# Top-k threshold search in the attention projection: counting shared between the Vector and Scalar engines

A Trainium2 kernel in raw Bass, reviewed for correctness before it was run.

## The reference

~~~python
import jax, jax.numpy as jnp
from jax import lax
import numpy as np
D_MODEL = 1024
BATCH = 1
SEQ = 1024
DEPTH = 2
DEC_BATCH = 1
DEC_SEQ = 32
PAST_LEN = 512
CHUNK = 64
N_MIXERS = 2
N_ATT = (DEPTH + N_MIXERS - 1) // N_MIXERS
N_REC = DEPTH // N_MIXERS
EPS = 1e-6
N_HEADS = 8
ATT_WIDTH = D_MODEL
HEAD_DIM = ATT_WIDTH // N_HEADS
N_KV_HEADS = 2
GROUP = N_HEADS // N_KV_HEADS
KV_WIDTH = N_KV_HEADS * HEAD_DIM
IDX_HEADS = 8
IDX_DIM = 128
MAX_SELECT = 256
QBLK = 128
ROPE_THETA = 10000.0
ATT_SCALE = HEAD_DIM ** -0.5
IDX_SCALE = (IDX_HEADS * IDX_DIM) ** -0.5
ATT_IN = 2 * ATT_WIDTH + 2 * KV_WIDTH + IDX_HEADS * IDX_DIM + IDX_DIM + IDX_HEADS
REC_HEADS = 8
REC_DK = 128
REC_DV = D_MODEL // REC_HEADS
REC_KW = REC_HEADS * REC_DK
REC_WIDTH = REC_HEADS * REC_DV
REC_IN = 2 * REC_KW + 2 * REC_WIDTH
kernel_name = 'dsa_hgrn2_streaming_step'
def split_cols(p, sizes):
    out = []
    off = 0
    for s in sizes:
        out.append(p[..., off:off + s])
        off += s
    return out
def rmsnorm(x, w):
    xf = x.astype(jnp.float32)
    y = xf * lax.rsqrt(jnp.mean(xf * xf, axis=-1, keepdims=True) + EPS)
    return (y * w.astype(jnp.float32)).astype(x.dtype)
def rope(x, pos):
    half = x.shape[-1] // 2
    inv = ROPE_THETA ** (-jnp.arange(half, dtype=jnp.float32) / half)
    ang = pos.astype(jnp.float32)[:, None] * inv[None, :]
    cos = jnp.cos(ang)[None, :, None, :]
    sin = jnp.sin(ang)[None, :, None, :]
    xf = x.astype(jnp.float32)
    x1, x2 = xf[..., :half], xf[..., half:]
    return jnp.concatenate([x1 * cos - x2 * sin, x2 * cos + x1 * sin], axis=-1).astype(x.dtype)
def attn_project(hn, w_in, pos):
    B, L, _ = hn.shape
    p = hn @ w_in
    q, k, v, z, qi, ki, wi = split_cols(p, [ATT_WIDTH, KV_WIDTH, KV_WIDTH, ATT_WIDTH, IDX_HEADS * IDX_DIM, IDX_DIM, IDX_HEADS])
    q = rope(q.reshape(B, L, N_HEADS, HEAD_DIM), pos)
    k = rope(k.reshape(B, L, N_KV_HEADS, HEAD_DIM), pos)
    v = v.reshape(B, L, N_KV_HEADS, HEAD_DIM)
    qi = rope(qi.reshape(B, L, IDX_HEADS, IDX_DIM), pos)
    ki = rope(ki.reshape(B, L, 1, IDX_DIM), pos)[:, :, 0]
    return q, k, v, z, qi, ki, wi
def dsa_attend(q, qi, wi, q_pos, k, v, ki, k_pos, n_sel):
    B, T = q.shape[:2]
    f32 = jnp.float32
    idx_logits = jnp.einsum('bthd,bsd->bths', qi.astype(f32), ki.astype(f32))
    score = jnp.einsum('bth,bths->bts', wi.astype(f32) * IDX_SCALE, jax.nn.relu(idx_logits))
    q_chunk = q_pos // CHUNK
    admissible = (k_pos[None, :] // CHUNK) <= q_chunk[:, None]
    score = jnp.where(admissible[None], score, -jnp.inf)
    _, sel = lax.top_k(score, n_sel)
    valid = (k_pos[sel] // CHUNK) <= q_chunk[None, :, None]
    take = jax.vmap(lambda rows, ids: rows[ids])
    k_sel = take(k, sel)
    v_sel = take(v, sel)
    qg = q.reshape(B, T, N_KV_HEADS, GROUP, HEAD_DIM)
    logits = jnp.einsum('btkgd,btskd->btkgs', qg, k_sel).astype(f32) * ATT_SCALE
    logits = jnp.where(valid[:, :, None, None, :], logits, -jnp.inf)
    probs = jax.nn.softmax(logits, axis=-1).astype(v.dtype)
    o = jnp.einsum('btkgs,btskd->btkgd', probs, v_sel)
    return o.reshape(B, T, N_HEADS, HEAD_DIM)
def attn_out(o, z, w_out):
    B, L = o.shape[:2]
    return (o.reshape(B, L, ATT_WIDTH) * jax.nn.silu(z)) @ w_out
def attn_prompt(hn, w_in, w_out):
    B, L, _ = hn.shape
    pos = jnp.arange(L, dtype=jnp.int32)
    q, k, v, z, qi, ki, wi = attn_project(hn, w_in, pos)
    n_sel = min(MAX_SELECT, L // 4)
    def block(b):
        start = b * QBLK
        sl = lambda a: lax.dynamic_slice_in_dim(a, start, QBLK, axis=1)
        qpos = start + jnp.arange(QBLK, dtype=jnp.int32)
        return dsa_attend(sl(q), sl(qi), sl(wi), qpos, k, v, ki, pos, n_sel)
    o = lax.map(block, jnp.arange(L // QBLK, dtype=jnp.int32))
    o = jnp.moveaxis(o, 0, 1).reshape(B, L, N_HEADS, HEAD_DIM)
    return attn_out(o, z, w_out), k, v, ki
def attn_sample(hn, w_in, w_out, ck, cv, cki):
    B, T, _ = hn.shape
    past = ck.shape[1]
    pos = past + jnp.arange(T, dtype=jnp.int32)
    q, k, v, z, qi, ki, wi = attn_project(hn, w_in, pos)
    k_all = jnp.concatenate([ck.astype(k.dtype), k], axis=1)
    v_all = jnp.concatenate([cv.astype(v.dtype), v], axis=1)
    ki_all = jnp.concatenate([cki.astype(ki.dtype), ki], axis=1)
    k_pos = jnp.arange(past + T, dtype=jnp.int32)
    n_sel = min(MAX_SELECT, (past + T) // 4)
    o = dsa_attend(q, qi, wi, pos, k_all, v_all, ki_all, k_pos, n_sel)
    return attn_out(o, z, w_out), k, v, ki
def rec_project(hn, w_in, lb):
    B, L, _ = hn.shape
    p = hn @ w_in
    q, fp, vi, z = split_cols(p, [REC_KW, REC_KW, REC_WIDTH, REC_WIDTH])
    f = lb + (1.0 - lb) * jax.nn.sigmoid(fp.astype(jnp.float32))
    q = jax.nn.silu(q.astype(jnp.float32)).reshape(B, L, REC_HEADS, REC_DK)
    g = jnp.log(f).reshape(B, L, REC_HEADS, REC_DK)
    k = (1.0 - f).reshape(B, L, REC_HEADS, REC_DK)
    v = vi.astype(jnp.float32).reshape(B, L, REC_HEADS, REC_DV)
    return q, k, v, g, z
def rec_chunk(S0, q, k, v, g):
    C = q.shape[1]
    b = jnp.cumsum(g, axis=1)
    causal = jnp.tril(jnp.ones((C, C), dtype=bool))
    diff = jnp.minimum(b[:, :, None] - b[:, None, :], 0.0)
    decay = jnp.where(causal[None, :, :, None, None], jnp.exp(diff), 0.0)
    scores = jnp.einsum('bthk,bshk,btshk->bhts', q, k, decay)
    o = jnp.einsum('bhts,bshv->bthv', scores, v) + jnp.einsum('bthk,bhkv->bthv', q * jnp.exp(b), S0)
    b_last = b[:, -1]
    S = jnp.exp(b_last)[..., None] * S0 + jnp.einsum('bshk,bshv->bhkv', k * jnp.exp(b_last[:, None] - b), v)
    return o, S
def rec_out(o, z, gnorm, w_out, dtype):
    B, L = o.shape[:2]
    o = o * lax.rsqrt(jnp.mean(o * o, axis=-1, keepdims=True) + EPS) * gnorm.astype(jnp.float32)
    o = o.reshape(B, L, REC_WIDTH) * jax.nn.silu(z.astype(jnp.float32))
    return o.astype(dtype) @ w_out
def rec_prompt(hn, w_in, w_out, gnorm, lb):
    B, L, _ = hn.shape
    q, k, v, g, z = rec_project(hn, w_in, lb)
    S0 = jnp.zeros((B, REC_HEADS, REC_DK, REC_DV), jnp.float32)
    n = L // CHUNK
    to_chunks = lambda a: jnp.moveaxis(a.reshape((B, n, CHUNK) + a.shape[2:]), 1, 0)
    def step(S, xs):
        o, S = rec_chunk(S, *xs)
        return S, o
    S, o = lax.scan(step, S0, (to_chunks(q), to_chunks(k), to_chunks(v), to_chunks(g)))
    o = jnp.moveaxis(o, 0, 1).reshape(B, L, REC_HEADS, REC_DV)
    return rec_out(o, z, gnorm, w_out, hn.dtype), S.astype(hn.dtype)
def rec_sample(hn, w_in, w_out, gnorm, lb, S0):
    q, k, v, g, z = rec_project(hn, w_in, lb)
    o, S = rec_chunk(S0.astype(jnp.float32), q, k, v, g)
    return rec_out(o, z, gnorm, w_out, hn.dtype), S.astype(S0.dtype)
def setup_inputs(seed: int = 0) -> dict:
    key = jax.random.key(seed)
    ks = jax.random.split(key, 14)
    nrm = lambda kk, shape, scale: jax.random.normal(kk, shape, jnp.float32) * scale
    return {
        'x_prompt': nrm(ks[0], (BATCH, SEQ, D_MODEL), 1.0),
        'x_sample': nrm(ks[1], (DEC_BATCH, DEC_SEQ, D_MODEL), 1.0),
        'cache_k': nrm(ks[2], (N_ATT, DEC_BATCH, PAST_LEN, N_KV_HEADS, HEAD_DIM), 1.0),
        'cache_v': nrm(ks[3], (N_ATT, DEC_BATCH, PAST_LEN, N_KV_HEADS, HEAD_DIM), 1.0),
        'cache_kidx': nrm(ks[4], (N_ATT, DEC_BATCH, PAST_LEN, IDX_DIM), 1.0),
        'state_rec': nrm(ks[5], (N_REC, DEC_BATCH, REC_HEADS, REC_DK, REC_DV), 0.3),
        'norm_w': 1.0 + nrm(ks[6], (DEPTH, D_MODEL), 0.02),
        'final_norm_w': 1.0 + nrm(ks[7], (D_MODEL,), 0.02),
        'att_w_in': nrm(ks[8], (N_ATT, D_MODEL, ATT_IN), D_MODEL ** -0.5),
        'att_w_out': nrm(ks[9], (N_ATT, ATT_WIDTH, D_MODEL), ATT_WIDTH ** -0.5),
        'rec_w_in': nrm(ks[10], (N_REC, D_MODEL, REC_IN), D_MODEL ** -0.5),
        'rec_w_out': nrm(ks[11], (N_REC, REC_WIDTH, D_MODEL), REC_WIDTH ** -0.5),
        'rec_gnorm_w': 1.0 + nrm(ks[12], (N_REC, REC_HEADS, REC_DV), 0.02),
        'rec_lb_logits': nrm(ks[13], (N_REC, REC_KW), 0.5),
    }
def reference(x_prompt, x_sample, cache_k, cache_v, cache_kidx, state_rec, norm_w, final_norm_w,
              att_w_in, att_w_out, rec_w_in, rec_w_out, rec_gnorm_w, rec_lb_logits):
    p_lb = jax.nn.softmax(rec_lb_logits.astype(jnp.float32), axis=0)
    lb = jnp.cumsum(p_lb, axis=0) - p_lb[0]
    h = x_prompt
    kp, vp, kip, sp = [], [], [], []
    for i in range(DEPTH):
        j = i // N_MIXERS
        hn = rmsnorm(h, norm_w[i])
        if i % N_MIXERS == 0:
            out, k, v, ki = attn_prompt(hn, att_w_in[j], att_w_out[j])
            kp.append(k)
            vp.append(v)
            kip.append(ki)
        else:
            out, s = rec_prompt(hn, rec_w_in[j], rec_w_out[j], rec_gnorm_w[j], lb[j])
            sp.append(s)
        h = h + out
    y_prompt = rmsnorm(h, final_norm_w)
    h = x_sample
    ks_, vs_, kis_, ss_ = [], [], [], []
    for i in range(DEPTH):
        j = i // N_MIXERS
        hn = rmsnorm(h, norm_w[i])
        if i % N_MIXERS == 0:
            out, k, v, ki = attn_sample(hn, att_w_in[j], att_w_out[j], cache_k[j], cache_v[j], cache_kidx[j])
            ks_.append(k)
            vs_.append(v)
            kis_.append(ki)
        else:
            out, s = rec_sample(hn, rec_w_in[j], rec_w_out[j], rec_gnorm_w[j], lb[j], state_rec[j])
            ss_.append(s)
        h = h + out
    y_sample = rmsnorm(h, final_norm_w)
    k_prompt = jnp.stack(kp)
    v_prompt = jnp.stack(vp)
    kidx_prompt = jnp.stack(kip)
    state_rec_prompt = jnp.stack(sp)
    k_sample = jnp.stack(ks_)
    v_sample = jnp.stack(vs_)
    kidx_sample = jnp.stack(kis_)
    state_rec_sample = jnp.stack(ss_)
    return (y_prompt, y_sample, k_prompt, v_prompt, kidx_prompt, state_rec_prompt,
            k_sample, v_sample, kidx_sample, state_rec_sample)
_drawn_inputs = setup_inputs
def setup_inputs(seed=0):
    import zlib
    import numpy as np
    out = dict(_drawn_inputs(seed))
    spreads = {}
    factors = {'state_rec': 7.621, 'final_norm_w': 2.863, 'rec_gnorm_w': 5.538}
    for name, (base, spread) in spreads.items():
        noise = np.random.default_rng([zlib.crc32(name.encode()), seed]).standard_normal(out[name].shape)
        drawn = base * np.exp(spread * noise) if base else spread * noise
        out[name] = __import__('jax').numpy.asarray(drawn.astype(out[name].dtype))
    for name, factor in factors.items():
        out[name] = (out[name] * factor).astype(out[name].dtype)
    return out
~~~

## The kernel before

This version passed the check below.

Parts that the change does not touch are left out, as marked.

~~~python
from contextlib import ExitStack
import numpy as np
import concourse.bass as bass
from concourse import mybir
ALU = mybir.AluOpType
ACT = mybir.ActivationFunctionType
AX = mybir.AxisListType
F32 = mybir.dt.float32
F32R = mybir.dt.float32r
BF16 = mybir.dt.bfloat16
U32 = mybir.dt.uint32
U8 = mybir.dt.uint8
P = 128
D = 1024
KT = D // P
SEQ, DEC, PAST = 1024, 32, 512
T = SEQ + DEC
NT = (T + P - 1) // P
SAMPLE = NT - 1
CW = T // 3
EPS = 1e-6
HEADS, KVH, GROUP, HD = 8, 2, 4, 128
IH = 8
ATT_SCALE = HD ** -0.5
IDX_SCALE = (IH * 128) ** -0.5
SEL_PROMPT, SEL_SAMPLE = 256, (PAST + DEC) // 4
BLK = 64
KEYS_S = PAST + DEC
FAR = -3.0e38
OFF = 1.0e30
Q0, K0, V0, Z0, QI0, KI0, WI0 = 0, 1024, 1280, 1536, 2560, 3584, 3712
WI_TILE = WI0 + IH - P
W_SLOTS = 3
TILES = [KI0, WI_TILE] + [QI0 + P * i for i in range(IH)] + [K0 + P * i for i in range(2 * KVH)]
for _i in range(HEADS):
    TILES += [Z0 + P * _i, Q0 + P * _i]
RH, DK, DV = 8, 128, 128
REC_Q, REC_F, REC_V, REC_Z = range(4)
REC_TILES = [(_part, _head) for _head in range(RH) for _part in (REC_F, REC_Q, REC_V, REC_Z)]
REC_SLOTS = 3
LEVELS = 6
G_FLOOR = 1.0e-19
def rows(t):
    return DEC if t == SAMPLE else P
def span(t):
    return slice(t * P, t * P + rows(t))
def keys(t):
    return KEYS_S if t == SAMPLE else P * (t + 1)
class Space:
# ... lines 50 to 56 left out
BIG = KT * T * 4
def build(nc, io):
    with ExitStack() as ctx:
        def sem(name):
            return ctx.enter_context(nc.semaphore(name))
        ps = [ctx.enter_context(nc.psum_tensor(f"bank{i}", [P, 512], F32)) for i in range(4)]
        wide = ctx.enter_context(nc.psum_tensor("wide", [P, 4, 512], F32))
# ... lines 64 to 70 left out
        S = dict(io=io, sem=sem, ps=ps, wide=wide, ident=ident, columns=columns, half=half, stats=stats,
# ... lines 72 to 84 left out
        S["q_dram"] = nc.dram_tensor("q_rotated", (HEADS, HD, T), F32, kind="Internal").ap()
        S["h_dram"] = nc.dram_tensor("residual", (T, D), F32, kind="Internal").ap()
        S["g_dram"] = nc.dram_tensor("gated", (RH, DV, T), F32, kind="Internal").ap()
# ... lines 88 to 123 left out
        final_out(nc, S)
def split_normed(dve, S, layer, bank, g, t, tr_ready, count, hi_done, lo_done, act_hi_done=None):
    r = rows(t)
    dve.wait_ge(tr_ready, count)
    x = bank.rearrange("p (k q) -> p k q", k=4)[:, :, 0:r]
    w = S["columns"][:, layer, 4 * g:4 * g + 4]
# ... lines 130 to 167 left out
def output_product(pe, S, g_parts, w_parts, t, n, u):
    return product(pe, S["ps"][u % 4][:], [lambda k, x=x: x[:, t % 2, k, :] for x in g_parts],
                   [lambda k, x=x: x[n][:, k, :] for x in w_parts])
def norm_stats_pool(pool, stats, half, t, squares_ready, count, pool_order, rstd_ready):
    r = rows(t)
    pool.wait_ge(squares_ready, count)
    pool.tensor_scalar(stats[0:r, 1, t:t + 1], stats[0:r, 0, t:t + 1], 1.0 / D, EPS, ALU.mult,
                       ALU.add).then_inc(pool_order, 1)
    pool.wait_ge(pool_order, t + 1)
    pool.tensor_tensor(stats[0:r, 2, t:t + 1], stats[0:r, 1, t:t + 1], half[0:r, :],
                       ALU.pow).then_inc(rstd_ready, 1)
def token_rows(io, t):
    if t == SAMPLE:
        return io["x_sample"][0]
    return io["x_prompt"][0, span(t), :]
def cached_keys(score):
    return score[:, 0:PAST // P * 384].rearrange("p (b c) -> p b c", b=PAST // P)
def input_norm(nc, S):
# ... lines 186 to 192 left out
    FIRST_WEIGHT = 3
# ... lines 194 to 199 left out
    with nc.Block() as block:
# ... lines 201 to 221 left out
        def _(act):
# ... lines 223 to 230 left out
            for t in range(NT):
# ... lines 232 to 235 left out
                act.activation(junk[0:r], xin[0:r, t % 3, :], ACT.Square,
                               accum_out=stats[0:r, 0, t:t + 1]).then_inc(squares_ready, 1)
                if t >= 2:
                    upper(t - 2)
# ... lines 240 to 252 left out
        def _(dve):
            def scale(t):
                r = rows(t)
                dve.wait_ge(rstd_ready, t + 1)
# ... lines 257 to 285 left out
def attention_project(nc, S, space):
# ... lines 287 to 298 left out
    for c, col in enumerate(tiles):
# ... lines 300 to 303 left out
        if col == WI_TILE:
            units += [("wi", c, part, None) for part in range(3)]
        elif col == V0:
            units += [("v", c, None, t) for t in range(NT)]
        elif col > V0 and col < Z0:
            continue
        elif Z0 <= col < QI0:
            units += [("gate", c, part, zT[:, (col - Z0) // P]) for part in range(3)]
        elif col < K0:
            units += [("q", c, part, col // P) for part in range(3)]
        else:
            target = kiT[:] if col == KI0 else qiT[:, (col - QI0) // P] if col >= QI0 else kT[:, (col - K0) // P]
            units += [("rope", c, part, target) for part in range(3)]
    N = len(units)
    dves = [u[0] == "rope" for u in units]
    n_act = list(range(N + 1))
    n_dve = [sum(dves[:i]) for i in range(N + 1)]
    n_rope = [sum(u[0] in ("rope", "q") for u in units[:i]) for i in range(N + 1)]
    n_q = [sum(u[0] == "q" for u in units[:i]) for i in range(N + 1)]
    n_score = [sum(u[0] == "score" for u in units[:i]) for i in range(N + 1)]
    last_wi = max(i for i, u in enumerate(units) if u[0] == "wi")
    first_score = next(i for i, u in enumerate(units) if u[0] == "score")
    last_of_tile = {u[1]: i for i, u in enumerate(units) if u[0] != "score"}
    second_v = tiles.index(V0) + 1
    last_of_tile[second_v] = last_of_tile[second_v - 1]
    assert (second_v - 1) % SLOTS + 1 == second_v % SLOTS
    after = {}
    for c in range(SLOTS, len(tiles)):
        after.setdefault(min(last_of_tile[c - SLOTS] + 2, last_of_tile[c - 1]), []).append(c)
    v_last = max(i for i, u in enumerate(units) if u[0] == "v")
    rows_before = {v_last + 4 + 3 * t: t for t in range(NT)}
    def rotated(i):
        kind, c, part, target = units[i]
        return relu[:, n_q[i] % 2, 0:CW] if kind == "q" else target[:, part * CW:(part + 1) * CW]
    const_in, cache_in, raw_in = S["tables_in"], S["cache_in"], S["raw_in"]
    cache_tr, cache_out = sem("cache_tr"), sem("cache_out")
    lo_done, wi_tr, wi_out = S["w_lo_done"], sem("wi_tr"), sem("wi_out")
    q_stored = [sem("q_stored0"), sem("q_stored1")]
    acc_ready = sem("acc_ready")
    act_read, dve_read = sem("act_read"), sem("dve_read")
    sin_done, cos_done, rope_done, ki_s_done = sem("sin_done"), sem("cos_done"), sem("rope_done"), sem("ki_s_done")
    scored, order = sem("scored"), sem("select_order")
    k_tr, k_out, stored, open_done = sem("k_tr"), sem("k_out"), [sem("stored0"), sem("stored1")], sem("open_done")
    v_stored = sem("v_stored")
    raw, w_hi, w_lo = S["w_raw"], S["w_hi"], S["w_lo"]
    w = (w_hi, w_lo)
    counts, limits, sel, bits, marks, ranks = (S[n] for n in ("counts", "limits", "sel", "bits", "marks", "ranks"))
    cos, sin = S["cos"], S["sin"]
    swapped = space("swapped", [P, 3, CW])
    relu = space("relu", [P, 2, 512])
    wi = space("wi", [P, NT, IH])
    kiTs = space("kiT_sample", [P, KEYS_S])
    NI = len(itiles)
    k_rows = ranks[:, 0:768].rearrange("p (s c) -> p s c", s=2)
    ck = cached_keys(score)
    wiT = score[0:DEC, 2048:2048 + T]
    with nc.Block() as block:
        @block.sync
        def _(sp):
            def load(c):
                if c >= SLOTS:
                    sp.wait_ge(acc_ready, last_of_tile[c - SLOTS] + 1)
                sp.dma_start(raw[:, c % SLOTS], w_in[:, :, tiles[c]:tiles[c] + P]).then_inc(raw_in[c % SLOTS], 16)
            def store_q(c, parts):
                for i, (kind, tile, part, head) in enumerate(units):
                    if kind == "q" and tile == c and part in parts:
                        sp.wait_ge(rope_done, n_rope[i + 1])
                        sp.dma_start(q_dram[head, :, part * CW:(part + 1) * CW],
                                     relu[:, n_q[i] % 2, 0:CW]).then_inc(q_stored[n_q[i] % 2], 16)
# ... lines 373 to 381 left out
            done = 0
            for c in range(SLOTS, len(tiles) + SLOTS):
                store_q(c - SLOTS, (0,))
                if c < len(tiles):
                    load(c)
                store_q(c - SLOTS, (1, 2))
# ... lines 388 to 401 left out
        def _(pe):
# ... lines 403 to 417 left out
            for i, (kind, c, part, target) in enumerate(units):
# ... lines 419 to 434 left out
                elif kind == "v":
                    last = product(pe, bank[:, 0:2 * P].rearrange("p (s c) -> p s c", s=2),
                                   [lambda k, x=x: x[:, k, token_block(target)[0]] for x in hn],
                                   [lambda k, x=x: x[:, c % SLOTS:c % SLOTS + 2, k, :] for x in w])
                else:
                    t, n = target, keys(target)
                    size = n if n <= 512 else n // 2
                    if i == first_score:
# ... lines 443 to 450 left out
                    last = pe.matmul(bank[0:rows(t), 0:size], qiT[:, c, span(t)],
                                     src[:, part * size:(part + 1) * size], start=True, stop=True)
                last.then_inc(acc_ready, 1)
        @block.scalar
        def _(act):
            def copy_cache():
                for j in range(3):
                    act.wait_ge(cache_tr, j + 1)
                    dst = kiTs[:, 0:PAST] if j == 2 else kTs[:, j, 0:PAST]
                    act.copy(dst, wide[:, j, :]).then_inc(cache_out, 1)
            def copy_rows(t):
                act.wait_ge(k_tr, t + 1)
                if t >= 2:
                    act.wait_ge(stored[t % 2], 32 * (t // 2))
                act.copy(k_rows[0:rows(t), t % 2, :], wide[0:rows(t), t % 2, 0:384]).then_inc(k_out, 1)
            for i, (kind, c, part, target) in enumerate(units):
                if i in rows_before:
                    copy_rows(rows_before[i])
                if i == 3:
                    copy_cache()
                act.wait_ge(acc_ready, i + 1)
                if kind in ("rope", "q"):
                    r = n_rope[i]
                    if r >= 3:
                        act.wait_ge(rope_done, r - 2)
                    act.copy(swapped[0:64, r % 3, :], ps[i % 4][64:128, 0:CW])
                    last = act.copy(swapped[64:128, r % 3, :], ps[i % 4][0:64, 0:CW])
                    if kind == "q":
                        if n_q[i] >= 2:
                            act.wait_ge(q_stored[n_q[i] % 2], 16 * (n_q[i] // 2))
                        last = act.copy(rotated(i), ps[i % 4][:, 0:CW])
                    last.then_inc(act_read, 1)
                elif kind == "wi":
                    act.mul(wiT[:, part * CW:(part + 1) * CW], ps[i % 4][P - DEC:P, 0:CW], IDX_SCALE).then_inc(act_read, 1)
                elif kind == "gate":
                    act.activation(target[:, part * CW:(part + 1) * CW], ps[i % 4][:, 0:CW],
                                   ACT.Silu).then_inc(act_read, 1)
                elif kind == "v":
                    act.copy(v[0:rows(target), target, :], ps[i % 4][token_block(target)[1], 0:256]).then_inc(act_read, 1)
                else:
                    s, r, n = n_score[i], rows(target), keys(target)
                    size = n if n <= 512 else n // 2
                    if s >= 2:
                        act.wait_ge(scored, s - 1)
                    act.activation(relu[0:r, s % 2, 0:size], ps[i % 4][0:r, 0:size], ACT.Relu).then_inc(act_read, 1)
                for c in after.get(i, []):
                    split_weights_hi(act, S, c)
        @block.gpsimd
        def _(pool):
            pool.memset(opened[:], 0.0).then_inc(open_done, 1)
            pool.wait_ge(open_done, 1)
            for t in range(2):
                end = (1, 3)[t] * P
                pool.memset(opened[0:BLK, end - BLK:end], -OFF).then_inc(open_done, 1)
            pending = []
            def add_sine():
                if pending:
                    i, r, dst = pending.pop()
                    if units[i][0] == "q":
                        pool.wait_ge(cos_done, n_q[i + 1])
                    else:
                        pool.wait_ge(dve_read, n_dve[i + 1])
                    pool.wait_ge(sin_done, r + 1)
                    pool.tensor_tensor(dst, dst, swapped[:, r % 3, :], ALU.add).then_inc(rope_done, 1)
            pool.wait_ge(const_in, 48)
            for i, (kind, c, part, target) in enumerate(units):
                if kind not in ("rope", "q"):
                    add_sine()
                    for c in after.get(i, []):
                        split_weights_lo(pool, S, c)
                    continue
# ... lines 522 to 530 left out
                if i == 2:
# ... lines 532 to 534 left out
                    pool.tensor_copy(kiTs[:, PAST:], kiT[:, SEQ:T]).then_inc(ki_s_done, 1)
                for c in after.get(i, []):
                    split_weights_lo(pool, S, c)
            add_sine()
        @block.vector
        def _(dve):
            n_order = 0
            def step(instruction):
                nonlocal n_order
                n_order += 1
                instruction.then_inc(order, 1)
            def link(instruction):
                step(instruction)
                dve.wait_ge(order, n_order)
            def tile(i, t):
                return score[0:rows(t), at[t]:at[t] + keys(t)]
            def close(t):
                if t != SAMPLE:
                    step(dve.memset(score[0:BLK, at[t] + keys(t) - BLK:at[t] + keys(t)], FAR))
            def flat(j):
                return sel[:, j, :]
            def begin():
                link(dve.memset(counts[:], 0.0))
                step(dve.memset(sel[:], 0.0))
                link(dve.memset(bits[:], 0))
                for t in itiles:
                    close(t)
                dve.wait_ge(order, n_order)
                for i, t in enumerate(itiles):
                    count(i, t, 0.0, ALU.is_ge, 0)
                dve.wait_ge(order, n_order)
                link(dve.tensor_tensor(flat(0), counts[:, 0:NI], limits[:, 0, :], ALU.is_ge))
                step(dve.tensor_scalar(flat(1), flat(0), 2.0, -1.0, ALU.mult, ALU.add))
                link(dve.tensor_tensor(flat(2), flat(0), limits[:, 2, :], ALU.mult))
                link(dve.tensor_tensor(flat(2), flat(2), limits[:, 1, :], ALU.add))
                turn()
            def turn():
                dve.wait_ge(order, n_order)
                for i, t in enumerate(itiles):
                    r = rows(t)
                    step(dve.tensor_scalar(tile(i, t), tile(i, t), sel[0:r, 1, i:i + 1], None, ALU.mult))
                dve.wait_ge(order, n_order)
                for t in itiles:
                    close(t)
                dve.wait_ge(order, n_order)
            def count(i, t, bound, op, first):
                r = rows(t)
                dve.wait_ge(order, n_order - (i > 0))
                step(dve.tensor_scalar(marks[0:r, i % 2, 0:keys(t)], tile(i, t), bound, 0.0, op, ALU.add,
                                       accum_out=counts[0:r, first + i:first + i + 1]))
            def search(bit):
                def propose():
                    link(dve.tensor_scalar(bits[:, 1, :], bits[:, 0, :], 1 << bit, None, ALU.bitwise_or))
                def decide():
                    dve.wait_ge(order, n_order)
                    link(dve.tensor_tensor(bits[:, 2, :], counts[:, 0:NI], flat(2), ALU.is_ge))
                    link(dve.copy_predicated(bits[:, 0, :], bits[:, 2, :], bits[:, 1, :]))
                return [(0, propose)] + [
                    (keys(t), lambda i=i, t=t: count(i, t, bits[0:rows(t), 1, i:i + 1].bitcast(F32), ALU.is_ge, 0))
                    for i, t in enumerate(itiles)] + [(300, decide)]
            dve.wait_ge(const_in, 48)
            work = [(4 * KEYS_S, begin)] + [step for bit in range(30, -1, -1) for step in search(bit)]
            begun, slack = False, 0
            for i, (kind, c, part, target) in enumerate(units):
                if kind == "rope":
                    dve.wait_ge(act_read, n_act[i + 1])
                    dst = rotated(i)
                    dve.tensor_tensor(dst, ps[i % 4][:, 0:CW], cos[:, part * CW:(part + 1) * CW],
                                      ALU.mult).then_inc(dve_read, 1)
                elif kind == "score":
                    s, r, n, h = n_score[i], rows(target), keys(target), c
                    size = n if n <= 512 else n // 2
                    dst = score[0:r, at[target] + part * size:at[target] + (part + 1) * size]
                    if s == 0:
                        dve.wait_ge(wi_tr, 1)
                        src = wide[:, 3, 0:NT * DEC].rearrange("p (t h) -> p t h", h=DEC)[:, :, DEC - IH:]
                        dve.tensor_copy(wi[:, 0:SAMPLE], src[:, 0:SAMPLE]).then_inc(wi_out, 1)
                        dve.tensor_copy(wi[0:DEC, SAMPLE], src[0:DEC, SAMPLE]).then_inc(wi_out, 1)
                        dve.wait_ge(wi_out, 2)
                        dve.wait_ge(cache_tr, 3)
                    dve.wait_ge(act_read, n_act[i + 1])
                    if h == 0:
                        dve.tensor_scalar(dst, relu[0:r, s % 2, 0:size], wi[0:r, target, h:h + 1], None,
                                          ALU.mult).then_inc(scored, 1)
                    else:
                        dve.wait_ge(scored, s)
                        dve.scalar_tensor_tensor(dst, relu[0:r, s % 2, 0:size], wi[0:r, target, h:h + 1], dst,
                                                 ALU.mult, ALU.add).then_inc(scored, 1)
                if kind != "score" and n_score[i] > 0:
                    if not begun:
                        begun = True
                        dve.wait_ge(scored, n_score[i])
                    if kind == "rope":
                        slack += 2650
                        while work[0][0] <= slack:
                            length, run = work.pop(0)
                            slack -= length
                            run()
            for length, run in work:
                run()
def attention(nc, S):
    sem, ps, wide, pT, q_dram = S["sem"], S["ps"], S["wide"], S["pT"], S["q_dram"]
    gT, kT, v, ident = S["gT"], S["kT"], S["v"], S["ident"]
    kTs, cv, score, opened = S["kTs"], S["cv"], S["score"], S["open"]
    items = [(t, h) for t in range(NT) for h in range(HEADS)]
    N, LAG, RING = len(items), 4, 5
    masks, off = {0: opened[:, 0:P], 1: opened[:, P:3 * P]}, 0
    for t in range(2, NT):
        masks[t] = score[0:rows(t), off:off + keys(t)]
        off += keys(t)
    def banks(i):
        n = (keys(items[i][0]) + P - 1) // P
        return [(a, min(4, n - a)) for a in range(0, n, 4)]
    first_bank = [sum(len(banks(j)) for j in range(i)) for i in range(N + 1)]
    def key_rows(t, j):
        return DEC if t == SAMPLE and j == PAST // P else P
    keys_done = sem("sample_keys_done")
    logits_ready, logits_read, exp_done = sem("logits_ready"), sem("logits_read"), sem("exp_done")
    inv_done, probs_ready, pT_ready, pT_out = sem("inv_done"), sem("probs_ready"), sem("pT_ready"), sem("pT_out")
    mixed, gated, order = sem("mixed"), sem("gated"), sem("mark_order")
    counts, limits, sel, bits, marks, ranks = (S[n] for n in ("counts", "limits", "sel", "bits", "marks", "ranks"))
    logits = wide[:].rearrange("p (s b) c -> p s (b c)", s=2)
    q_in, wo_in = [sem("q_in0"), sem("q_in1")], sem("wo_in")
# ... lines 658 to 662 left out
    with nc.Block() as block:
# ... lines 664 to 680 left out
        def _(pe):
# ... lines 682 to 708 left out
            def mix(g, quarter):
                t, h = items[4 * g]
                kv, r = h // GROUP, rows(t)
                if quarter == 0:
                    pe.wait_ge(pT_out, first_bank[4 * g + 4])
                    if g >= 2:
                        pe.wait_ge(gated, g - 1)
                n = (keys(t) + P - 1) // P
                for j in range((n * quarter + 3) // 4, (n * (quarter + 1) + 3) // 4):
                    kr = key_rows(t, j)
                    src = cv[:, j] if t == SAMPLE and j < PAST // P else v[0:kr, SAMPLE if t == SAMPLE else j]
                    last = pe.matmul(ps[2 + g % 2][:, 0:4 * r].rearrange("p (g q) -> p g q", g=4),
                                     src[:, kv * HD:(kv + 1) * HD], pT[0:kr, g % 2, j, :, 0:r],
# ... lines 722 to 729 left out
                if i >= LAG + 4:
                    mix((i - LAG - 4) // 4, (i - LAG) % 4)
        @block.vector
        def _(dve):
            n_order = 0
            def link(instruction):
                nonlocal n_order
                n_order += 1
                instruction.then_inc(order, 1)
                dve.wait_ge(order, n_order)
            def marking(t):
                i, r, n, x = t - 2, rows(t), keys(t), masks[t]
                sign, bound, left = (sel[0:r, j, i:i + 1] for j in (1, 3, 4))
                above, on, rank = marks[0:r, 0, 0:n], marks[0:r, 1, 0:n], ranks[0:r, 0:n]
                def start():
                    link(dve.tensor_tensor(bound, bits[0:r, 0, i:i + 1].bitcast(F32), sign, ALU.mult))
                    link(dve.tensor_scalar(x, x, sign, None, ALU.mult))
                    if t != SAMPLE:
                        link(dve.memset(x[0:BLK, n - BLK:n], FAR))
                return [
                    start,
                    lambda: link(dve.tensor_scalar(above, x, bound, 0.0, ALU.is_gt, ALU.add,
                                                   accum_out=counts[0:r, i:i + 1])),
                    lambda: link(dve.tensor_scalar(on, x, bound, None, ALU.is_equal)),
                    lambda: link(dve.tensor_tensor(left, limits[0:r, 0, i:i + 1], counts[0:r, i:i + 1], ALU.subtract)),
                    lambda: link(dve.tensor_tensor_scan(rank, on, on, 0.0, ALU.add, ALU.max)),
                    lambda: link(dve.scalar_tensor_tensor(rank, rank, left, on, ALU.is_le, ALU.mult)),
                    lambda: link(dve.scalar_tensor_tensor(rank, rank, 1.0, above, ALU.subtract, ALU.add)),
                    lambda: link(dve.tensor_scalar(x, rank, OFF, None, ALU.mult)),
                ]
            def shift(i):
                t, h = items[i]
                r, n = rows(t), keys(t)
                dve.wait_ge(logits_ready, i + 1)
                if i >= RING:
                    dve.wait_ge(pT_ready, first_bank[i - RING + 1])
                dve.tensor_tensor_reduce(out=probs[0:r, i % RING, 0:n], in0=logits[0:r, i % 2, 0:n],
                                         in1=masks[t], scale=-ATT_SCALE, scalar=3.0e38, op0=ALU.add,
                                         op1=ALU.min, accum_out=low[0:r, 0, i:i + 1]).then_inc(logits_read, 1)
            def divide(i):
                t, h = items[i]
                r, n = rows(t), keys(t)
                dve.wait_ge(exp_done, i + 1)
                dve.reciprocal(low[0:r, 2, i:i + 1], low[0:r, 1, i:i + 1]).then_inc(inv_done, 1)
# ... lines 774 to 795 left out
        def _(act):
            for i in range(N + LAG):
                if i < N:
# ... lines 799 to 801 left out
                    act.activation(probs[0:r, i % RING, 0:n], probs[0:r, i % RING, 0:n], ACT.Exp, scale=-1.0,
                                   bias=low[0:r, 0, i:i + 1], accum_out=low[0:r, 1, i:i + 1]).then_inc(exp_done, 1)
                if i >= LAG:
                    t, h = items[i - LAG]
# ... lines 806 to 817 left out
def attention_out(nc, S):
# ... lines 819 to 838 left out
    with nc.Block() as block:
# ... lines 840 to 879 left out
        def _(dve):
# ... lines 881 to 890 left out
            for t in range(NT):
# ... lines 892 to 898 left out
                for n in range(2):
# ... lines 900 to 905 left out
                    dve.tensor_tensor(h[0:r, t % 2, n * 512:(n + 1) * 512], product_rows,
                                      xin[0:r, t % 2, n * 512:(n + 1) * 512], ALU.add).then_inc(h_ready, 1)
                dve.wait_ge(h_ready, 2 * t + 2)
                dve.wait_ge(rstd_ready, t + 1)
# ... lines 910 to 917 left out
        def _(act):
# ... lines 919 to 925 left out
            for t in range(NT):
# ... lines 927 to 938 left out
                act.activation(junk[0:r], h[0:r, t % 2, :], ACT.Square,
                               accum_out=stats[0:r, 0, t:t + 1]).then_inc(squares_ready, 1)
            for c in range(REC_SLOTS):
                rec_weights_hi(act, S, c)
# ... lines 943 to 960 left out
def recurrence(nc, S):
    io, sem, ps, wide, hn = S["io"], S["sem"], S["ps"], S["wide"], (S["hn_hi"], S["hn_lo"])
    g_dram, ident, columns, half = S["g_dram"], S["ident"], S["columns"], S["half"]
    SLOTS = REC_SLOTS
    PER_HEAD = 12
    products, at = [], {}
    def plan(kind, head, g, level=None):
        at[kind, head, g, level] = len(products)
        products.append((kind, head, g, level))
# ... lines 970 to 1002 left out
    STORED = RH - 2
# ... lines 1004 to 1051 left out
    with nc.Block() as block:
# ... lines 1053 to 1069 left out
        def _(pe):
            def project(i):
# ... lines 1072 to 1078 left out
                last.then_inc(acc_ready, 1)
            def multiply(kind, head, g, level=None):
                i = at[kind, head, g, level]
                if i >= 4:
# ... lines 1083 to 1088 left out
                for j, c in enumerate(range(cs.start, cs.stop)):
# ... lines 1090 to 1099 left out
                    elif kind == "state":
                        if j == 0:
                            pe.wait_ge(act_read, n_act[max(at["k_T", head, g, None], at["v_T", head, g, None]) + 1])
                        last = pe.matmul(wide[:, i % 4, j * P:(j + 1) * P], kbT[0:r, c, :], v[0:r, slot, c, :],
                                         start=True, stop=True)
# ... lines 1105 to 1154 left out
        def _(act):
# ... lines 1156 to 1169 left out
            act.wait_ge(lb_done, 1)
            act.activation(bound[:, 1, :], bound[:, 0, :], ACT.Exp).then_inc(lb_exp, 1)
            def forget_gate(head):
                if head >= 2:
# ... lines 1174 to 1193 left out
            for p in range(RH):
# ... lines 1195 to 1202 left out
                if p:
                    act.wait_ge(product_ready, at["v_T", p - 1, 2, None] + 1)
                for j in range(6, 9):
                    read_projection(u + j)
# ... lines 1207 to 1211 left out
                if p >= 2:
                    act.wait_ge(dve_read, n_dve[at["out_T", p - 2, 2, None] + 1])
                for j in range(9, 12):
                    read_projection(u + j)
# ... lines 1216 to 1228 left out
        def _(pool):
# ... lines 1230 to 1232 left out
            def keep(head):
                pool.wait_ge(g_ready, head + 1)
                pool.tensor_scalar(k[:, head % 2, :], k[:, head % 2, :], -1.0, 1.0, ALU.mult, ALU.add).then_inc(k_ready, 1)
            def store_gated(head):
                pool.wait_ge(dve_read, n_dve[at["out_T", head, 2, None] + 1])
                pool.dma_start(g_dram[head], gT[:]).then_inc(g_stored, 16)
            keep(0)
            split(SLOTS)
            for head in range(RH):
                slot = head % 2
                if head >= 2:
                    pool.wait_ge(product_ready, at["out", head - 2, 2, None] + 1)
                    pool.wait_ge(dve_read, states_done(head - 2))
                pool.dma_start(s0[:, slot, :], io["state_rec"][0, 0, head]).then_inc(s0_in[slot], 16)
# ... lines 1247 to 1272 left out
                for c in range(2):
                    cs, r = ((slice(0, SAMPLE), P), (slice(SAMPLE, NT), DEC))[c]
                    pool.wait_ge(act_read, n_act[at["out", head, 1 + c, None] + 1])
                    pool.tensor_tensor(squares[0:r, cs], o[0:r, cs], o[0:r, cs], ALU.mult).then_inc(squares_done, 1)
                pool.wait_ge(sums_done, 2 * head + 2)
                pool.tensor_scalar(sums[:, 1, :], sums[:, 0, :], 1.0 / DV, EPS, ALU.mult, ALU.add).then_inc(mean_done, 1)
                pool.wait_ge(mean_done, head + 1)
                pool.tensor_tensor(sums[:, 2, :], sums[:, 1, :], half[:].to_broadcast([P, NT]),
# ... lines 1281 to 1288 left out
        def _(dve):
            n_order = 0
            def link(instruction):
                nonlocal n_order
                n_order += 1
                instruction.then_inc(order, 1)
                dve.wait_ge(order, n_order)
            x = columns[:, 2, :]
            dve.tensor_tensor(bound[:, 0, :], x, x, ALU.subtract).then_inc(lb_done, 1)
            link(dve.memset(reset[:], 1.0))
            link(dve.memset(reset[:, 0:T:P], 0.0))
# ... lines 1300 to 1307 left out
            def gate_out(head):
                if head >= STORED:
                    dve.wait_ge(acc_ready, RH * PER_HEAD)
                for g in range(3):
                    i = at["out_T", head, g, None]
                    tokens, cs, r = group(g)
                    if g == 0 and head:
                        dve.wait_ge(g_stored, 16 * min(head, STORED))
                    dve.wait_ge(product_ready, i + 1)
                    dve.scalar_tensor_tensor(gT[:, tokens] if head < STORED else S["gT"][:, head, tokens],
                                             wide[:, i % 4, 0:(cs.stop - cs.start) * r], columns[:, 3, head:head + 1],
                                             zT[:, head % 2, tokens], ALU.mult, ALU.mult).then_inc(dve_read, 1)
            def differences(head):
                if head:
                    dve.wait_ge(product_ready, at["out", head - 1, 2, None] + 1)
                dve.wait_ge(log_done, head + 1)
                link(dve.tensor_scalar(logs[:], logs[:], 0.0, None, ALU.min))
                dve.tensor_tensor_scan(b[:, 0:T], reset[:], logs[:], 0.0, ALU.mult, ALU.add).then_inc(diff_ready, 1)
                dve.wait_ge(diff_ready, 9 * head + 1)
                bc = b[:, 0:SEQ].rearrange("p (c x) -> p c x", x=P)
# ... lines 1328 to 1359 left out
            def forget(head):
                dve.wait_ge(acc_read, head * PER_HEAD + 3)
                dve.tensor_scalar(k[:, head % 2, :], k[:, head % 2, :], bound[:, 5, head:head + 1], bound[:, 4, head:head + 1], ALU.mult,
                                  ALU.add).then_inc(f_ready, 1)
                dve.wait_ge(f_ready, head + 1)
                dve.tensor_scalar(logs[:], k[:, head % 2, :], G_FLOOR, 1.0, ALU.max, ALU.min).then_inc(g_ready, 1)
            def carry(head):
                slot = head % 2
# ... lines 1368 to 1390 left out
            def select_pairs(head):
# ... lines 1392 to 1400 left out
                for level in range(LEVELS):
                    for g in pair_groups(level):
# ... lines 1403 to 1411 left out
                        dve.wait_ge(dve_read, n_dve[before[g] + 1])
                        dve.copy_predicated(dst, mask.unsqueeze(1).to_broadcast([r, n, blocks, m]), part).then_inc(dve_read, 1)
                        before[g] = i
            sets = ((slice(0, SAMPLE), P), (slice(SAMPLE, NT), DEC))
            def norm_sums(head):
                for c, (cs, r) in enumerate(sets):
                    dve.wait_ge(squares_done, 2 * head + c + 1)
                    dve.tensor_reduce(sums[0:r, 0, cs], squares[0:r, cs], AX.X, ALU.add).then_inc(sums_done, 1)
            def norm(head):
                dve.wait_ge(rstd_done, head + 1)
# ... lines 1422 to 1441 left out
def final_out(nc, S):
# ... lines 1443 to 1457 left out
    with nc.Block() as block:
# ... lines 1459 to 1482 left out
        def _(dve):
# ... lines 1484 to 1488 left out
            for t in range(NT):
# ... lines 1490 to 1493 left out
                for n in range(2):
# ... lines 1495 to 1500 left out
                    half_row = h[0:r, t % 2, n * 512:(n + 1) * 512]
                    dve.tensor_tensor(half_row, product_rows, half_row, ALU.add).then_inc(h_ready, 1)
                dve.wait_ge(h_ready, 2 * t + 2)
                dve.wait_ge(rstd_ready, t + 1)
# ... lines 1505 to 1511 left out
        def _(act):
# ... lines 1513 to 1517 left out
            for t in range(NT):
# ... lines 1519 to 1529 left out
                act.activation(junk[0:r], h[0:r, t % 2, :], ACT.Square,
                               accum_out=stats[0:r, 0, t:t + 1]).then_inc(squares_ready, 1)
        @block.gpsimd
        def _(pool):
# ... lines 1534 to 1537 left out
INPUTS = ["x_prompt", "x_sample", "cache_k", "cache_v", "cache_kidx", "state_rec", "norm_w", "final_norm_w",
          "att_w_in", "att_w_out", "rec_w_in", "rec_w_out", "rec_gnorm_w", "rec_lb_logits"]
OUTPUTS = [("y_prompt", (1, SEQ, D)), ("y_sample", (1, DEC, D)), ("k_prompt", (1, 1, SEQ, KVH, HD)),
# ... lines 1541 to 1563 left out
def kernel(**inputs):
# ... lines 1565 to 1570 left out
    for name, a in given.items():
        arrays[f"in_{name}"] = a
        io[name] = nc.dram_tensor(f"in_{name}", a.shape, mybir.dt.from_np(a.dtype), kind="ExternalInput").ap()
    for name, shape in OUTPUTS:
        io[name] = nc.dram_tensor(f"out_{name}", shape, F32, kind="ExternalOutput").ap()
# ... lines 1576 to 1579 left out
~~~

## The change

The bitwise search for each query's selection threshold ran wholly on the Vector engine. This version gives the two largest prompt tiles (6 and 7) to the Scalar engine, which counts with a `Sign` activation and a summed accumulator while it works through the remaining projection units. The Vector engine counts the other tiles with `is_lt` and compares all counts with a precomputed limit in `sel[:, 3]`, using two alternating rows of `bits`. A final `next_float` pass corrects the sign count where the threshold equals a key exactly.

~~~diff
--- before.py
+++ after.py
@@ -329,8 +329,15 @@
     assert (second_v - 1) % SLOTS + 1 == second_v % SLOTS
     after = {}
     for c in range(SLOTS, len(tiles)):
         after.setdefault(min(last_of_tile[c - SLOTS] + 2, last_of_tile[c - 1]), []).append(c)
+    BITS, PACE = 31, 6000
+    rope_last = max(i for i, u in enumerate(units) if u[0] == "rope")
+    counted_after, time = {}, 0
+    for i, u in enumerate(units):
+        if i > rope_last:
+            time += 2900 if u[0] == "v" else 3850
+            counted_after[i] = min(BITS, time // PACE)
     v_last = max(i for i, u in enumerate(units) if u[0] == "v")
     rows_before = {v_last + 4 + 3 * t: t for t in range(NT)}
     def rotated(i):
         kind, c, part, target = units[i]
@@ -342,8 +349,9 @@
     acc_ready = sem("acc_ready")
     act_read, dve_read = sem("act_read"), sem("dve_read")
     sin_done, cos_done, rope_done, ki_s_done = sem("sin_done"), sem("cos_done"), sem("rope_done"), sem("ki_s_done")
     scored, order = sem("scored"), sem("select_order")
+    proposed, act_counted = sem("proposed"), sem("act_counted")
     k_tr, k_out, stored, open_done = sem("k_tr"), sem("k_out"), [sem("stored0"), sem("stored1")], sem("open_done")
     v_stored = sem("v_stored")
     raw, w_hi, w_lo = S["w_raw"], S["w_hi"], S["w_lo"]
     w = (w_hi, w_lo)
@@ -353,8 +361,10 @@
     relu = space("relu", [P, 2, 512])
     wi = space("wi", [P, NT, IH])
     kiTs = space("kiT_sample", [P, KEYS_S])
     NI = len(itiles)
+    SIGNED = (itiles.index(6), itiles.index(7))
+    signs = space("signs", [P, D], BF16)
     k_rows = ranks[:, 0:768].rearrange("p (s c) -> p s c", s=2)
     ck = cached_keys(score)
     wiT = score[0:DEC, 2048:2048 + T]
     with nc.Block() as block:
@@ -462,8 +472,17 @@
                 act.wait_ge(k_tr, t + 1)
                 if t >= 2:
                     act.wait_ge(stored[t % 2], 32 * (t // 2))
                 act.copy(k_rows[0:rows(t), t % 2, :], wide[0:rows(t), t % 2, 0:384]).then_inc(k_out, 1)
+            def count_signs(step):
+                act.wait_ge(proposed, step + 1)
+                for i in SIGNED:
+                    t = itiles[i]
+                    act.activation(signs[0:rows(t), 0:keys(t)], score[0:rows(t), at[t]:at[t] + keys(t)], ACT.Sign,
+                                   bias=bits[0:rows(t), (step + 1) % 2, i:i + 1].bitcast(F32), scale=-1.0,
+                                   accum_out=counts[0:rows(t), i:i + 1]).then_inc(act_counted, 1)
+                    act.wait_ge(act_counted, len(SIGNED) * step + SIGNED.index(i) + 1)
+            counted = 0
             for i, (kind, c, part, target) in enumerate(units):
                 if i in rows_before:
                     copy_rows(rows_before[i])
                 if i == 3:
@@ -494,8 +513,14 @@
                         act.wait_ge(scored, s - 1)
                     act.activation(relu[0:r, s % 2, 0:size], ps[i % 4][0:r, 0:size], ACT.Relu).then_inc(act_read, 1)
                 for c in after.get(i, []):
                     split_weights_hi(act, S, c)
+                while counted < counted_after.get(i, 0):
+                    count_signs(counted)
+                    counted += 1
+            while counted < BITS:
+                count_signs(counted)
+                counted += 1
         @block.gpsimd
         def _(pool):
             pool.memset(opened[:], 0.0).then_inc(open_done, 1)
             pool.wait_ge(open_done, 1)
@@ -560,17 +585,18 @@
                 for t in itiles:
                     close(t)
                 dve.wait_ge(order, n_order)
                 for i, t in enumerate(itiles):
-                    count(i, t, 0.0, ALU.is_ge, 0)
+                    count(i, t, 0.0, ALU.is_ge, NI)
                 dve.wait_ge(order, n_order)
-                link(dve.tensor_tensor(flat(0), counts[:, 0:NI], limits[:, 0, :], ALU.is_ge))
+            def turn():
+                link(dve.tensor_tensor(flat(0), counts[:, NI:2 * NI], limits[:, 0, :], ALU.is_ge))
                 step(dve.tensor_scalar(flat(1), flat(0), 2.0, -1.0, ALU.mult, ALU.add))
                 link(dve.tensor_tensor(flat(2), flat(0), limits[:, 2, :], ALU.mult))
                 link(dve.tensor_tensor(flat(2), flat(2), limits[:, 1, :], ALU.add))
-                turn()
-            def turn():
-                dve.wait_ge(order, n_order)
+                for i, t in enumerate(itiles):
+                    step(dve.tensor_scalar(sel[:, 3, i:i + 1], flat(2)[:, i:i + 1], -2.0 if i in SIGNED else -1.0,
+                                           keys(t) + 1.0, ALU.mult, ALU.add))
                 for i, t in enumerate(itiles):
                     r = rows(t)
                     step(dve.tensor_scalar(tile(i, t), tile(i, t), sel[0:r, 1, i:i + 1], None, ALU.mult))
                 dve.wait_ge(order, n_order)
@@ -581,21 +607,42 @@
                 r = rows(t)
                 dve.wait_ge(order, n_order - (i > 0))
                 step(dve.tensor_scalar(marks[0:r, i % 2, 0:keys(t)], tile(i, t), bound, 0.0, op, ALU.add,
                                        accum_out=counts[0:r, first + i:first + i + 1]))
-            def search(bit):
+            def search(n):
+                old, new = bits[:, n % 2, :], bits[:, (n + 1) % 2, :]
                 def propose():
-                    link(dve.tensor_scalar(bits[:, 1, :], bits[:, 0, :], 1 << bit, None, ALU.bitwise_or))
+                    dve.tensor_scalar(new, old, 1 << (BITS - 1 - n), None, ALU.bitwise_or).then_inc(proposed, 1)
+                    dve.wait_ge(proposed, n + 1)
                 def decide():
                     dve.wait_ge(order, n_order)
-                    link(dve.tensor_tensor(bits[:, 2, :], counts[:, 0:NI], flat(2), ALU.is_ge))
-                    link(dve.copy_predicated(bits[:, 0, :], bits[:, 2, :], bits[:, 1, :]))
-                return [(0, propose)] + [
-                    (keys(t), lambda i=i, t=t: count(i, t, bits[0:rows(t), 1, i:i + 1].bitcast(F32), ALU.is_ge, 0))
-                    for i, t in enumerate(itiles)] + [(300, decide)]
+                    dve.wait_ge(act_counted, len(SIGNED) * (n + 1))
+                    link(dve.tensor_tensor(bits[:, 2, :], counts[:, 0:NI], flat(3), ALU.is_ge))
+                    link(dve.copy_predicated(new, bits[:, 2, :], old))
+                propose()
+                for i, t in enumerate(itiles):
+                    if i not in SIGNED:
+                        count(i, t, bits[0:rows(t), (n + 1) % 2, i:i + 1].bitcast(F32), ALU.is_lt, 0)
+                decide()
+            def next_float():
+                found, up = bits[:, BITS % 2, :], bits[:, (BITS + 1) % 2, :]
+                link(dve.tensor_scalar(up, found, 0x7F800000, None, ALU.bitwise_and))
+                link(dve.tensor_scalar(up.bitcast(F32), up.bitcast(F32), 2.0 ** -23, None, ALU.mult))
+                link(dve.tensor_tensor(up.bitcast(F32), found.bitcast(F32), up.bitcast(F32), ALU.add))
+                link(dve.memset(counts[:, 0:NI], 0.0))
+                for i in SIGNED:
+                    t = itiles[i]
+                    count(i, t, bits[0:rows(t), (BITS + 1) % 2, i:i + 1].bitcast(F32), ALU.is_ge, 0)
+                dve.wait_ge(order, n_order)
+                link(dve.tensor_tensor(bits[:, 2, :], counts[:, 0:NI], flat(2), ALU.is_ge))
+                for i in range(NI):
+                    if i not in SIGNED:
+                        step(dve.memset(bits[:, 2, i:i + 1], 0))
+                dve.wait_ge(order, n_order)
+                link(dve.copy_predicated(found, bits[:, 2, :], up))
             dve.wait_ge(const_in, 48)
-            work = [(4 * KEYS_S, begin)] + [step for bit in range(30, -1, -1) for step in search(bit)]
-            begun, slack = False, 0
+            work = [begin, turn]
+            begun = False
             for i, (kind, c, part, target) in enumerate(units):
                 if kind == "rope":
                     dve.wait_ge(act_read, n_act[i + 1])
                     dst = rotated(i)
@@ -623,16 +670,13 @@
                 if kind != "score" and n_score[i] > 0:
                     if not begun:
                         begun = True
                         dve.wait_ge(scored, n_score[i])
-                    if kind == "rope":
-                        slack += 2650
-                        while work[0][0] <= slack:
-                            length, run = work.pop(0)
-                            slack -= length
-                            run()
-            for length, run in work:
-                run()
+                    if kind == "rope" and work:
+                        work.pop(0)()
+            for n in range(BITS):
+                search(n)
+            next_float()
 def attention(nc, S):
     sem, ps, wide, pT, q_dram = S["sem"], S["ps"], S["wide"], S["pT"], S["q_dram"]
     gT, kT, v, ident = S["gT"], S["kT"], S["v"], S["ident"]
     kTs, cv, score, opened = S["kTs"], S["cv"], S["score"], S["open"]
@@ -741,9 +785,9 @@
                 i, r, n, x = t - 2, rows(t), keys(t), masks[t]
                 sign, bound, left = (sel[0:r, j, i:i + 1] for j in (1, 3, 4))
                 above, on, rank = marks[0:r, 0, 0:n], marks[0:r, 1, 0:n], ranks[0:r, 0:n]
                 def start():
-                    link(dve.tensor_tensor(bound, bits[0:r, 0, i:i + 1].bitcast(F32), sign, ALU.mult))
+                    link(dve.tensor_tensor(bound, bits[0:r, 1, i:i + 1].bitcast(F32), sign, ALU.mult))
                     link(dve.tensor_scalar(x, x, sign, None, ALU.mult))
                     if t != SAMPLE:
                         link(dve.memset(x[0:BLK, n - BLK:n], FAR))
                 return [
~~~

## The check

The check is the build for the chip, then a run in the instruction-level simulator with its race detector on. The run must end, and the outputs must be finite and agree with the reference within bounds. The ways it can end:

A. it passes
B. a data race: two accesses to the same memory (SBUF, PSUM or DRAM) that nothing orders, a PSUM bank conflict among them
C. a semaphore race: a wait that different increments can meet, or an increment or clear that is not ordered with a wait and can change what the wait sees
D. deadlock or hang: instructions wait on each other for ever, whether the build finds the cycle, the simulator stops, or the run times out
E. NaN or inf turns up in an output or on the way
F. wrong values: finite, but they differ from the reference by more than the check allows
G. a read of memory that was never written or still holds another tile's data, or an access out of bounds
H. the build refuses the kernel: no space, an operand or instruction that the hardware rules do not allow, or a check of the builder such as low-precision accumulation
I. the chip stops the program with an error

## The review, before the run

**Handshake.** `propose` increments `proposed` once per step, 31 in all. `count_signs(step)` waits for `step + 1`. ACT adds two to `act_counted` per step and waits on itself after each activation, so `signs` is safe to reuse. `decide` waits for `2 * (n + 1)`. Each semaphore has one producer.

**Deadlock.** ACT counts only after units beyond `rope_last`. The Vector loop has no wait after its last rope unit, so it reaches `search(0)` without needing later ACT work. By the table, 9 × 2900 + 48 × 3850 = 210900, and 210900 / 6000 exceeds 31. The trailing `while` covers any remainder. The search has no wait of its own on PE or Pool, and each proposal needs only the ACT counts of earlier steps, so there is no cycle.

**Races.**
- `bits[(n+1)%2]` is rewritten by `copy_predicated` only after `act_counted`. The next proposal writes the other row, whose ACT reads ended a step earlier.
- Within the search steps, ACT and DVE write disjoint columns of `counts`. ACT's next write follows a `proposed` increment issued after the linked `decide`.
- Score tiles 6 and 7 are last changed in `turn`, which ends in a wait on `order`.
- In `count`, skipping indices 4 and 5 leaves the `marks` slots alternating 0,1,0,1,0, so waiting for `n_order - 1` is still enough.

**Arithmetic in live rows.**
- For `is_lt`, rejecting when `n_lt >= keys + 1 - k` is exact.
- For signs, the sum is `keys - n_ge - n_gt`, so the step accepts when `n_ge + n_gt >= 2k`. This ends at the k-th value or one float below it. `next_float` tests the next float with `is_ge` and repairs the latter. A power-of-two boundary and a zero threshold both work.
- FAR keys give +1 without overflow.
- The result is in `bits[:, 1]`, and `marking` reads that row.

**Space and shapes.** `counts[:, NI:2*NI]` needs 14 columns. The old code sliced `counts[:, 0:NI]` beside `counts[:]`, which suggests there is room. `sel` already has rows 3 and 4. `signs` adds 2 KiB per partition through an allocator that is not shown.

**Least trusted: partitions 32 to 127 of the sample column (i = 6).** The sample tile has 32 rows, so `count` writes only `counts[0:32, 6]`. The remaining rows hold the 0.0 of `begin`'s memset. `decide`, `propose` and `next_float` all run on 128 partitions.

Before the change, zero meant "no keys at or above the bound". With a positive limit the bit was refused and those rows stayed 0. Now zero means "no keys below the bound", and the predicate rejects.

If the limits are filled for every partition, `flat(0)` is 0 there because 0 < 136. Then `flat(2)` = 544 − 136 + 1 = 409, and `sel[:, 3]` = 545 − 409 = 136. Since 0 >= 136 is false, the bit is kept at every step. If the limits are zero there, the comparison is 0 >= 545 and the bit is again kept. After 31 steps those entries hold `0x7FFFFFFF`, a NaN pattern.

During the search this is harmless: the full-partition operations on `bits` are integer ones, and the float bounds are sliced to `0:rows(t)`. `next_float` then treats whole rows as floats:
- `bitwise_and` with `0x7F800000` leaves +inf.
- `link(dve.tensor_scalar(up.bitcast(F32), up.bitcast(F32), 2.0 ** -23, None, ALU.mult))` reads and writes inf.
- The following add reads the NaN in `found` and writes NaN.

The later `memset(bits[:, 2, i:i+1], 0)` keeps this out of the result but does not stop the arithmetic. The outputs would be right, but a simulator that checks operands for non-finite values stops here. Slicing to live rows, or clearing the unused entries before `next_float`, would avoid it. The main uncertainties are whether intermediates are checked and what the hidden limits hold.

Chances: A 27%, B 3%, C 1%, D 3%, E 54%, F 4%, G 3%, H 5%, I 0%.

Forecast: E

## The result

The version produced NaN or inf.

~~~text
NonfiniteError: bits_80 has 96 nonfinite elements, 10.714285714285714%
~~~

## The repair

A later version passed the same check. Against the failing version:

~~~diff
--- before.py
+++ after.py
@@ -573,19 +573,20 @@
                 dve.wait_ge(order, n_order)
             def tile(i, t):
                 return score[0:rows(t), at[t]:at[t] + keys(t)]
             def close(t):
                 if t != SAMPLE:
                     step(dve.memset(score[0:BLK, at[t] + keys(t) - BLK:at[t] + keys(t)], FAR))
             def flat(j):
                 return sel[:, j, :]
             def begin():
-                link(dve.memset(counts[:], 0.0))
+                link(dve.memset(counts[:, NI:2 * NI], 0.0))
+                link(dve.memset(counts[:, 0:NI], 2.0 * KEYS_S * P))
                 step(dve.memset(sel[:], 0.0))
                 link(dve.memset(bits[:], 0))
                 for t in itiles:
                     close(t)
                 dve.wait_ge(order, n_order)
                 for i, t in enumerate(itiles):
                     count(i, t, 0.0, ALU.is_ge, NI)
                 dve.wait_ge(order, n_order)
             def turn():
~~~

## Why

The fault lies in lanes that hold no query. Two parts of the change combine to make them nonfinite: the accept test is inverted, and `next_float` then does float arithmetic on a whole row of `bits`.

**Which lanes.** `marking` maps tile t to column i = t - 2, so `itiles` is tiles 2 to 8 and NI is 7. The sample tile is column 6 and has `rows(t)` = 32. Each step `count` writes `counts[0:r, first + i:first + i + 1]`, so partitions 32 to 127 of column 6 are never counted. They keep the value from `link(dve.memset(counts[:], 0.0))`.

**What zero now means.** The old search accepted a bit when the number of keys at or above the bound reached the limit. In the Vector engine's columns, column 6 among them, the new search counts keys below the bound, and `link(dve.copy_predicated(new, bits[:, 2, :], old))` restores the old bits when `counts >= flat(3)`.

In the idle lanes the count is 0. The filling of `limits` is not printed, but two natural fills give the same outcome:
- The sample limits on all partitions give `flat(3)` = 545 - 409 = 136.
- Zeros give `flat(0)` = 1, `flat(2)` = 0 and `flat(3)` = 545.

Either way 0 is smaller, nothing is restored, and every proposed bit stays. `propose` sets bit 30 first, so after eight steps (bits 30 to 23) the exponent is all ones. After 31 steps the lane holds 0x7FFFFFFF.

**Where it becomes a float.** During the search the operations over all partitions of these rows are integer ones, and the float bounds are cut to `0:rows(t)`. `next_float` masks the whole row with 0x7F800000, which leaves the bits of +inf in the idle lanes. Then this line reads inf and writes inf: `link(dve.tensor_scalar(up.bitcast(F32), up.bitcast(F32), 2.0 ** -23, None, ALU.mult))`.

**The numbers in the message.** 96 is 128 - 32. 96 out of 128 × 7 = 896 is 10.714285714285714 %. That fits a flagged view of one full row of `bits` with one column bad in partitions 32 to 127. Of the float views printed, only those in `next_float` have that shape.

**The repair.** The line that removes the fault is `link(dve.memset(counts[:, 0:NI], 2.0 * KEYS_S * P))`. It seeds the search columns with 2 × 544 × 128 = 139264, above either value of `flat(3)`. Idle lanes now reject every bit and stay 0, and in `next_float` 0 × 2^-23 + 0 is finite. Live entries are overwritten by their counters before every `decide`, so their results do not change.

The other line, `link(dve.memset(counts[:, NI:2 * NI], 0.0))`, keeps the old zero seed for the columns that `begin` fills and `turn` reads. It is the remainder of the split memset and does not act on the fault. The repair is a cure: the bad values are never formed, and no check is bypassed.

**Not settled.** The message names no line, so whether the checker objected to the read or the write of the multiply is not shown. The add after it would also meet 96 bad elements, but it comes later. The true contents of `limits` in the idle lanes are not shown either.

## On a chip

By the code printed, probably no harm: `marking` and `count` slice `bits` to the live rows, and column 6 of the final mask is set to 0 by `step(dve.memset(bits[:, 2, i:i + 1], 0))`. The Trainium skill's page "VectorE: DVE Perf Modes" says that each partition lane is independent, so the inf and NaN would stay in idle lanes. No chip run is shown.

## The review in hindsight

The forecast and the place were both right. The deciding step was to ask what the lanes that no counter writes would hold, and what that value means under the new test: "Now zero means "no keys below the bound", and the predicate rejects."

The review tried two possible contents of the hidden `limits`, got 136 and 545 for the reject limit, and found every bit kept in both. It then looked for the first place where such a pattern is used as a float over all partitions. That separated the harmless 31 steps from the multiply in `next_float`.

It also saw that clearing the mask in `bits[:, 2, i:i+1]` protects the result and comes too late for the arithmetic. Of its two remaining doubts, whether intermediates are checked is answered by the message, which names `bits_80` and no output; what the hidden `limits` hold is still not shown.

The remedies it suggested, slicing to live rows or clearing the unused entries, differ from the later version's, which seeds `counts` so that idle lanes reject. They are not run.

## What to carry to other kernels

When a test is inverted, recheck the value that padded lanes carry: a zero seed that is harmless under "at least" can mean "always accept" under "fewer than". For every instruction over all 128 partitions, list the tiles with fewer rows and work out what the idle partitions hold at that point. Bit patterns built as integers need this most where they are first read as floats, because the simulator can stop on an inf in a lane that no output uses. A mask applied after the arithmetic does not protect the arithmetic.
